# A change to a kernel

A Trainium2 kernel in Tile for eight cores. Each change is traced through the code before it is run; then its result is given, and at the end why.

## The inputs

From the reference program:

~~~python
D_MODEL = 1024
BATCH = 1
SEQ = 512
DEPTH = 1
CHUNK = 64
D_BRANCH = D_MODEL // 2
D_CONV = D_BRANCH
CONV_WIDTH = 3
D_RWKV = D_BRANCH
RWKV_HEAD_DIM = 64
RWKV_HEADS = D_RWKV // RWKV_HEAD_DIM
DECAY_LORA = 64
AICL_LORA = 64
GATE_LORA = 128
MEM_LEN = 256
MEM_HEADS = 4
D_MEM = D_BRANCH
MEM_HEAD_DIM = D_MEM // MEM_HEADS
N_BRANCH = 3
D_IN_PROJ = 3 * D_CONV + 3 * D_RWKV + D_MEM
N_GROUPS = 8
EXPERTS_PER_GROUP = 8
N_EXPERTS = N_GROUPS * EXPERTS_PER_GROUP
TOP_K = 2
D_EXPERT = 512
ROUTE_BLOCK = 128
NORM_EPS = 1e-6
GN_EPS = 64e-5
kernel_name = "hybrid_conv_rwkv7_memxattn_hmoe_block"
~~~

The reference program's inputs, by name, type and shape, before any split over the cores:

~~~text
x: bfloat16 [1, 512, 1024]
mem: bfloat16 [1, 256, 1024]
g_mix: bfloat16 [1, 1024]
g_mem: bfloat16 [1, 1024]
w_in: bfloat16 [1, 1024, 3584]
conv_w: bfloat16 [1, 512, 3]
mu_rkv: bfloat16 [1, 3, 512]
mu_wag: bfloat16 [1, 3, 1024]
w_lora1: bfloat16 [1, 1024, 64]
w_lora2: bfloat16 [1, 64, 512]
w0: bfloat16 [1, 512]
a_lora1: bfloat16 [1, 1024, 64]
a_lora2: bfloat16 [1, 64, 512]
a0: bfloat16 [1, 512]
g_lora1: bfloat16 [1, 1024, 128]
g_lora2: bfloat16 [1, 128, 512]
k_k: bfloat16 [1, 512]
k_a: bfloat16 [1, 512]
r_k: bfloat16 [1, 8, 64]
ln_x_w: bfloat16 [1, 512]
ln_x_b: bfloat16 [1, 512]
w_kv_mem: bfloat16 [1, 1024, 1024]
w_branch: bfloat16 [1, 3, 512, 1024]
w_gate: bfloat16 [1, 1024, 3072]
b_gate: bfloat16 [1, 3072]
w_o: bfloat16 [1, 1024, 1024]
g_ffn: bfloat16 [1, 1024]
w_router_group: bfloat16 [1, 1024, 8]
b_router_group: bfloat16 [1, 8]
w_router_expert: bfloat16 [1, 1024, 64]
b_router_expert: bfloat16 [1, 64]
w_exp_gate: bfloat16 [1, 64, 1024, 512]
w_exp_up: bfloat16 [1, 64, 1024, 512]
w_exp_down: bfloat16 [1, 64, 512, 1024]
g_final: bfloat16 [1024]
~~~

## The kernel

This version passes the check below. Parts that the changes do not touch are left out, as marked.

~~~python
import numpy as np
import ml_dtypes
import concourse.bass as bass
import concourse.tile as tile
from concourse import mybir
F32 = mybir.dt.float32
BF = mybir.dt.bfloat16
F16 = mybir.dt.float16
U32 = mybir.dt.uint32
I32 = mybir.dt.int32
ALU = mybir.AluOpType
ACTF = mybir.ActivationFunctionType
AX = mybir.AxisListType
GRP = [list(range(8))]
ALL8 = ("core_a", "core_b", "hbm")
CAP = 48
NS = 8 * CAP
NF = 11
NFF = 4
EOFF = [0, 8, 16, 24, 32, 40, 124, 136, 144, 159, 167.25, 56, 64, 90, 98, 106, 114, 48, 82] + [0, 8, 16, 24, 32]
KDEC = float(np.exp(-0.5))
def input_shard_spec():
    return {
        "w_lora1": (None, None, ALL8),
        "a_lora1": (None, None, ALL8),
        "g_lora1": (None, None, ALL8),
        "w_lora2": (None, None, ALL8),
        "a_lora2": (None, None, ALL8),
        "g_lora2": (None, None, ALL8),
        "w0": (None, ALL8),
        "a0": (None, ALL8),
        "k_k": (None, ALL8),
        "k_a": (None, ALL8),
        "ln_x_w": (None, ALL8),
        "ln_x_b": (None, ALL8),
        "mu_rkv": (None, None, ALL8),
        "r_k": (None, ALL8, None),
        "conv_w": (None, ALL8, None),
        "w_branch": (None, None, None, ALL8),
        "w_exp_gate": (None, ALL8, None, None),
        "w_exp_up": (None, ALL8, None, None),
        "w_exp_down": (None, ALL8, None, None),
    }
def _const_f32():
    s = np.arange(128)[:, None] % 64
    t = np.arange(64)[None, :]
    ident = np.eye(128)
    mu_s = s < t
    mu_i = s <= t
    ml = s > t
    iota = np.broadcast_to(np.arange(128)[None, :], (128, 128))
    cent = np.concatenate([np.eye(64) - 1.0 / 64, np.zeros((64, 64))])
    return np.concatenate([ident, mu_s, mu_i, ml, iota, cent], axis=1).astype(np.float32)
def _const_bf():
    p = np.arange(128)
    u = (p[:, None] < p[None, :]).astype(np.float32)
    ones = np.ones((128, 128), np.float32)
    return np.concatenate([np.eye(128), u, ones], axis=1).astype(ml_dtypes.bfloat16)
class InOrder:
    def __init__(self, tc, eng, dma=False):
        self.tc, self.eng, self.dma = tc, eng, dma
    def __getattr__(self, name):
        f = getattr(self.eng, name)
        def call(*a, **k):
            r = f(*a, **k)
            if self.dma or "dma_start" not in name:
                self.tc.keep_in_program_order(r)
            return r
        return call
def kernel(tc, ins, outs, dbg=None):
    nc = tc.nc
    V, A, T, P = InOrder(tc, nc.vector), InOrder(tc, nc.scalar), InOrder(tc, nc.tensor), InOrder(tc, nc.gpsimd)
    SP = InOrder(tc, nc.sync, True)
    out = outs[0]
    pid = nc.sync.partition_id()
    hv = {}
    def tap(name, ap):
        if dbg is not None and name in dbg:
            SP.dma_start(out=dbg[name], in_=ap)
    cf_d = nc.inline_tensor(_const_f32(), name="cst_f32")
    cb_d = nc.inline_tensor(_const_bf(), name="cst_bf")
    row = np.zeros((8, 12), np.float32)
    for c in range(8):
        row[c, 0:8] = c * 8 + np.arange(8) + 1
        row[c, 8] = c
    row_d = nc.inline_tensor(row, name="cst_row")
    fa_d = nc.dram_tensor("fa_rows", [1024, 1024], BF)
    from contextlib import ExitStack
    es = ExitStack()
    with es:
        cp = es.enter_context(tc.tile_pool(name="const", bufs=1))
        pp = es.enter_context(tc.psum_pool(name="psum", bufs=8))
        gp = es.enter_context(tc.tile_pool(name="glob", bufs=1))
        bp = es.enter_context(tc.tile_pool(name="big", bufs=1))
        def ps(shape, dt=F32, name="ps"):
            return pp.tile(shape, dt, tag="ps", name=name, bufs=5)
        def pf(shape, dt=F32, name="pf"):
            return pp.tile(shape, dt, tag="pf", name=name, bufs=2)
        def pg1(shape, dt=F32, name="pg"):
            return pp.tile(shape, dt, tag="pg", name=name, bufs=1)
        def at(kb, shape, dt, name):
            return bp.tile(shape, dt, name=name, offset=int(kb * 1024))
        mixes = ExitStack()
        mp = mixes.enter_context(tc.tile_pool(name="mix", bufs=1))
        def mt(shape, dt, name, **kw):
            return mp.tile(shape, dt, name=name, **kw)
        def f5(slot, shape, dt, name):
            return at(136 + 2.0625 * slot, shape, dt, name)
        def ff(shape, dt, name):
            return mp.tile(shape, dt, name=name, tag="ff", bufs=NFF)
        def warm(n, rhs, k):
            pw_ = pg1([128, 512])
            for _ in range(n):
                T.matmul(pw_[:, 0:rhs.shape[1]], identb[0:k, :], rhs, start=True, stop=True)
        wu = at(0, [128, 512], BF, "wu")
        V.memset(wu[:], 0.0)
        pwu = pf([128, 512])
        for _ in range(9):
            T.matmul(pwu[:], wu[:, 0:128], wu[:], start=True, stop=True)
        cb = cp.tile([128, 384], BF, name="cb")
        A.dma_start(out=cb[:], in_=cb_d[:])
        identb = cb[:, 0:128]
        ustrict = cb[:, 128:256]
        onesb = cb[:, 256:384]
        x_sb = at(106, [128, 4, 1024], BF, "x_sb")
        xv = ins["x"][0].rearrange("(tt p) d -> p tt d", p=128)
        SP.dma_start(out=x_sb[:, 0, :], in_=xv[:, 0, :])
        SP.dma_start(out=x_sb[:, 1, :], in_=xv[:, 1, :])
        SP.dma_start(out=x_sb[:, 2, :], in_=xv[:, 2, :])
        SP.dma_start(out=x_sb[:, 3, :], in_=xv[:, 3, :])
        gm = mt([128, 8], BF, "gm")
        A.dma_start(out=gm[:], in_=ins["g_mix"][0].rearrange("(p k) -> p k", k=8))
        muw = mt([128, 3, 8], BF, "muw")
        A.dma_start(out=muw[:], in_=ins["mu_wag"][0].rearrange("i (p k) -> p i k", k=8))
        l1 = mt([128, 8, 32], BF, "l1")
        P.dma_start(out=l1[:, :, 0:8], in_=ins["w_lora1"][0].rearrange("(p k) c -> p k c", k=8))
        P.dma_start(out=l1[:, :, 8:16], in_=ins["a_lora1"][0].rearrange("(p k) c -> p k c", k=8))
        P.dma_start(out=l1[:, :, 16:32], in_=ins["g_lora1"][0].rearrange("(p k) c -> p k c", k=8))
        cf = cp.tile([128, 512], F32, name="cf")
        ident = cf[:, 0:128]
        maskMQ = cf[:, 128:256]
        maskL = cf[:, 256:320]
        iota = cf[:, 320:448]
        cent = cf[0:64, 448:512]
        w_in = at(122, [128, 8, 256], BF, "w_in")
        w_inb = at(126, [128, 8, 256], BF, "w_inb")
        wv = ins["w_in"][0].rearrange("(p k) c -> p k c", k=8)
        def load_win(i):
            blk = [3, 4, 5, 0, 1, 2][i]
            w = w_inb if i >= 4 else w_in
            SP.dma_start(out=w[:, :, 64 * (i % 4):64 * (i % 4) + 64], in_=wv[:, :, bass.ds(pid * 64 + 512 * blk, 64)])
        hq = (pid // 2) * 128
        rmask = f5(6, [64, 512], F32, "rmask")
        small = mt([128, 16], BF, "small")
        V.memset(small[:], 0.0)
        vec = lambda ap: ap.rearrange("(p o) -> p o", o=1)
        load_win(0)
        load_win(1)
        mus = mt([64, 3], BF, "mus")
        SP.dma_start(out=mus[:], in_=ins["mu_rkv"][0].rearrange("i c -> c i"))
        SP.dma_start(out=small[64:128, 0:1], in_=vec(ins["k_k"][0]))
        load_win(2)
        load_win(3)
        SP.dma_start(out=small[0:64, 0:1], in_=vec(ins["w0"][0]))
        SP.dma_start(out=small[0:64, 1:2], in_=vec(ins["a0"][0]))
        SP.dma_start(out=small[0:64, 8:9], in_=vec(ins["k_a"][0]))
        l2 = mt([64, 2, 64], BF, "l2")
        SP.dma_start(out=l2[:, 0, :], in_=ins["w_lora2"][0])
        SP.dma_start(out=l2[:, 1, :], in_=ins["a_lora2"][0])
        mem_sb = at(90, [128, 2, 1024], BF, "mem_sb")
        w_kv = at(84, [128, 8, 256], BF, "w_kv")
        SP.dma_start(out=mem_sb[:], in_=ins["mem"][0].rearrange("(t p) d -> p t d", p=128))
        gmm = mt([128, 8], BF, "gmm")
        SP.dma_start(out=gmm[:], in_=ins["g_mem"][0].rearrange("(p k) -> p k", k=8))
        kvv = ins["w_kv_mem"][0].rearrange("(p k) c -> p k c", k=8)
        SP.dma_start(out=w_kv[:, :, 0:128], in_=kvv[:, :, bass.ds(hq, 128)])
        SP.dma_start(out=w_kv[:, :, 128:256], in_=kvv[:, :, bass.ds(hq + 512, 128)])
        P.memset(rmask[:], 1.0)
        P.memset(rmask[:].rearrange("p (c t) -> p c t", t=64)[:, :, 0:1], 0.0)
        gl2 = mt([128, 64], BF, "gl2")
        P.dma_start(out=gl2[:], in_=ins["g_lora2"][0])
        P.dma_start(out=small[0:64, 4:5], in_=vec(ins["r_k"][0, 0]))
        P.dma_start(out=small[0:64, 5:8], in_=ins["conv_w"][0])
        w_rt = gp.tile([128, 8, 72], BF, name="w_rt")
        b_rt = gp.tile([64, 72], BF, name="b_rt")
        gff = gp.tile([128, 8], BF, name="gff")
        gfin = gp.tile([128, 1024], BF, name="gfin")
        crow = gp.tile([128, 12], F32, name="crow")
        exw = {}
        pend = [(e, m) for e in range(8) for m in range(3)]
        def gate(w, g):
            w0_ = w[0:1]
            while len(w0_.shape) > 2:
                w0_ = w0_[:, 0]
            P.tensor_copy(w0_[:, 0:1], g)
        def load_experts(n, g=None):
            for i in range(n):
                if not pend:
                    return
                e, m = pend.pop(0)
                w = at(EOFF[3 * e + m], [128, 4, 1024] if m == 2 else [128, 8, 512], BF, f"wx{e}{m}")
                if g is not None:
                    gate(w, g)
                if m < 2:
                    SP.dma_start(out=w[:], in_=ins["w_exp_up" if m else "w_exp_gate"][0, e].rearrange("(p k) f -> p k f", k=8))
                else:
                    SP.dma_start(out=w[:], in_=ins["w_exp_down"][0, e].rearrange("(k p) f -> p k f", p=128))
                exw[e, m] = w
        mhalf = cp.tile([128, 8], F32, name="mhalf")
        V.memset(mhalf[:], -0.5)
        def rsq(o, i):
            n, f = o.shape
            P.tensor_tensor(o, i, mhalf[0:n, 0:f], op=ALU.pow)
        xT = at(114, [128, 8, 512], BF, "xT")
        ssq = mt([128, 4], F32, "ssq")
        rst = mt([128, 4], F32, "rst")
        rsth = mt([128, 2, 4], BF, "rsth")
        l1s = at(130, [128, 8, 128], BF, "l1s")
        pmg = mt([128, 2, 3, 8], F32, "pmg")
        gmf = mt([128, 8], F32, "gmf")
        V.tensor_copy(gmf[:], gm[:])
        gmb3 = gmf[:].unsqueeze(1).to_broadcast([128, 3, 8])
        V.tensor_tensor(pmg[:, 1, :, :], muw[:], gmb3, op=ALU.mult)
        V.tensor_tensor(pmg[:, 0, :, :], gmb3, pmg[:, 1, :, :], op=ALU.subtract)
        l1t = f5(2, [128, 8, 64], F32, "l1t")
        for i, (c0, c1) in enumerate([(0, 8), (8, 16), (16, 32)]):
            w = c1 - c0
            for q in range(2):
                P.tensor_tensor(l1t[:, :, 32 * q + c0:32 * q + c1], l1[:, :, c0:c1],
                                pmg[:, q, i, :].unsqueeze(2).to_broadcast([128, 8, w]), op=ALU.mult)
        for tt in range(4):
# ... lines 232 to 244 left out
        def gx_h(kt):
            A.mul(gxh[:, kt, :], xT[:, kt, :], gmf[:, kt:kt + 1])
        def gx_l(eng, kt):
            if eng is P:
                gxt = f5(7 + kt % 2, [128, 512], F32, "gxt")
                P.tensor_tensor(gxt[:], xT[:, kt, :], gmf[:, kt:kt + 1].to_broadcast([128, 512]), op=ALU.mult)
                P.tensor_tensor(gxl[:, kt, :], gxt[:], gxh[:, kt, :], op=ALU.subtract)
                return
            eng.scalar_tensor_tensor(gxl[:, kt, :], xT[:, kt, :], gmf[:, kt:kt + 1], gxh[:, kt, :], op0=ALU.mult, op1=ALU.subtract)
# ... lines 254 to 259 left out
        def bcast_rows(o, hl, n):
            for tt in range(o.shape[1] // 128):
                for h in range(2):
                    T.matmul(o[:, tt * 128:(tt + 1) * 128], hl[:, h, tt:tt + 1].to_broadcast([128, n]), identb, start=(h == 0), stop=(h == 1))
        pl = ps([128, 512])
        for kt in range(8):
            T.matmul(pl[:], l1s[:, kt, :], xT[:, kt, :], start=(kt == 0), stop=(kt == 7))
            if kt == 1:
                bcast_rows(pbc[:], rsth, 128)
        rbc = mt([128, 512], F32, "rbc")
        A.copy(rbc[:], pbc[:])
        gx_l(V, 1)
        ls = f5(0, [128, 513], F32, "ls")
        V.memset(ls[:, 0:1], 0.0)
        V.tensor_tensor(ls[:, 1:513], pl[:], rbc[:], op=ALU.mult)
        lp = f5(1, [32, 512], F32, "lp")
        lq = f5(2, [32, 512], F32, "lq")
# ... lines 277 to 286 left out
        P.tensor_copy(gmmf[:], gmm[:])
        def wk_split(k0):
            k_ = slice(k0, k0 + 2)
            t_ = slice(k0 % 4, k0 % 4 + 2)
            P.tensor_tensor(wkt[:, t_, :], w_kv[:, k_, :], gmmf[:, k_].unsqueeze(2).to_broadcast([128, 2, 256]), op=ALU.mult)
            P.tensor_copy(wkh[:, k_, :], wkt[:, t_, :])
            P.tensor_tensor(w_kv[:, k_, :], wkt[:, t_, :], wkh[:, k_, :], op=ALU.subtract)
# ... lines 294 to 302 left out
        for kt in (2, 3, 6, 7):
            gx_l(V, kt)
        def mm8(o, wfn, lo, ks=range(8), cols=slice(0, 512)):
            src = gxl if lo else gxh
            for kt in ks:
                T.matmul(o, wfn(kt), src[:, kt, cols], start=(kt == 0 and not lo), stop=(lo and kt == 7))
        mx = at(98, [128, 8, 256], BF, "mx")
        mss = mt([128, 2], F32, "mss")
        mssh = mt([128, 2, 4], BF, "mssh")
        def f_msq(tt):
            junk = ff([128, 1024], BF, "junkm")
            A.activation(junk[:], mem_sb[:, tt, :], ACTF.Square, accum_out=mss[:, tt:tt + 1])
        def f_mt(kg):
            pt = pf([128, 2, 256], BF)
            for ki in range(2):
                kt = 2 * kg + ki
                for tt in range(2):
                    T.transpose(pt[:, ki, tt * 128:(tt + 1) * 128], mem_sb[:, tt, :].rearrange("t (p k) -> t p k", k=8)[:, :, kt], identb)
            A.copy(mx[:, 2 * kg:2 * kg + 2, :], pt[:])
        g1t = mt([1, 1], F32, "g1t")
        P.tensor_copy(g1t[:], lw[0:1, 0:1])
        g1 = g1t[:]
        gate(w_inb, g1)
        load_win(4)
        load_win(5)
        SP.dma_start(out=w_inb[:, :, 128:256], in_=wv[:, :, bass.ds(hq + 3072, 128)])
        SP.dma_start(out=cf[:], in_=cf_d[:])
        w_br = at(78, [128, 3, 4, 128], BF, "w_br")
        w_gt = at(72, [128, 8, 3, 128], BF, "w_gt")
        lnwb = mt([128, 2, 64], BF, "lnwb")
        SP.dma_start(out=lnwb[:, 0, :], in_=ins["ln_x_w"][0].partition_broadcast(128))
        SP.dma_start(out=lnwb[:, 1, :], in_=ins["ln_x_b"][0].partition_broadcast(128))
        gtv = ins["w_gate"][0].rearrange("(p k) (n c) -> p k n c", k=8, n=3)
        gate(w_gt, g1)
        for n in range(3):
            SP.dma_start(out=w_gt[:, :, n, :], in_=gtv[:, :, n, bass.ds(pid * 128, 128)])
        bgt = mt([128, 3], BF, "bgt")
        bgv = ins["b_gate"][0].rearrange("(n c) -> c n", n=3)
        SP.dma_start(out=bgt[:], in_=bgv[bass.ds(pid * 128, 128), :])
        gate(w_br, g1)
        for n in range(3):
            SP.dma_start(out=w_br[:, n, :, :], in_=ins["w_branch"][0, n].rearrange("(k p) c -> p k c" if n == 2 else "(p k) c -> p k c", p=128))
        load_experts(6, g1)
        SP.dma_start(out=crow[:], in_=row_d[:][bass.ds(pid, 1), :].rearrange("o c -> (o c)").partition_broadcast(128))
        SP.dma_start(out=w_rt[:, :, 0:8], in_=ins["w_router_group"][0].rearrange("(p k) c -> p k c", k=8))
        SP.dma_start(out=w_rt[:, :, 8:72], in_=ins["w_router_expert"][0].rearrange("(p k) c -> p k c", k=8))
        SP.dma_start(out=b_rt[:, 0:8], in_=ins["b_router_group"][0].partition_broadcast(64))
        SP.dma_start(out=b_rt[:, 8:72], in_=ins["b_router_expert"][0].partition_broadcast(64))
        SP.dma_start(out=gff[:], in_=ins["g_ffn"][0].rearrange("(p k) -> p k", k=8))
        SP.dma_start(out=gfin[:], in_=ins["g_final"][:].partition_broadcast(128))
        w_os = [None, None]
        wov = ins["w_o"][0].rearrange("(k p) c -> p k c", p=128)
        def load_wo(i, kb, g=None):
            t_ = w_os[i] = at(kb, [128, 4, 1024], BF, f"w_o{i}")
            if g is not None:
                gate(t_, g)
            SP.dma_start(out=t_[:], in_=wov[:, 4 * i:4 * i + 4, :])
        load_wo(1, 48, g1)
        wk_split(0)
        wk_split(2)
        f_msq(0)
        f_msq(1)
        def f_mss():
            V.tensor_scalar(mss[:], mss[:], 1.0 / 1024, 1e-6, op0=ALU.mult, op1=ALU.add)
            rsq(mss[:], mss[:])
            P.tensor_copy(mssh[:, 0, 0:2], mss[:])
            P.tensor_tensor(mssh[:, 1, 0:2], mss[:], mssh[:, 0, 0:2], op=ALU.subtract)
        mbc = mt([128, 256], F32, "mbc")
        kT = at(174.25, [128, 256], F32, "kT")
        vm = at(134, [128, 2, 128], F32, "vm")
        pkv = [None] * 3
        def f_mbc():
            pmb = pf([128, 256])
            bcast_rows(pmb[:], mssh, 128)
            A.copy(mbc[:], pmb[:])
        def f_k(h):
            if h == 0:
                pkv[0] = pf([128, 256])
            w = (wkh, w_kv)[h]
            for kt in range(8):
                T.matmul(pkv[0][:], w[:, kt, 0:128], mx[:, kt, :], start=(h == 0 and kt == 0), stop=(h == 1 and kt == 7))
        def f_v(tt):
            if tt == 0:
                pkv[1] = pf([128, 2, 128])
            pvm = pkv[1][:, tt, :]
            for kt in range(8):
                for h, w in enumerate((wkh, w_kv)):
                    T.matmul(pvm, mx[:, kt, tt * 128:(tt + 1) * 128], w[:, kt, 128:256], start=(h == 0 and kt == 0), stop=(h == 1 and kt == 7))
        def f_kv():
            V.tensor_tensor(kT[:], pkv[0][:], mbc[:], op=ALU.mult)
            for tt in range(2):
                V.tensor_scalar(vm[:, tt, :], pkv[1][:, tt, :], mss[:, tt:tt + 1], None, op0=ALU.mult)
        sm = mt([128, 16], F32, "sm")
        V.tensor_copy(small[64:128, 2:3], mus[:, 1:2])
        V.tensor_copy(small[0:64, 2:3], mus[:, 0:1])
        V.tensor_copy(small[0:64, 3:4], mus[:, 2:3])
        V.tensor_copy(sm[:, 0:9], small[:, 0:9])
        V.tensor_scalar(sm[:, 9:11], sm[:, 2:4], -1.0, 1.0, op0=ALU.mult, op1=ALU.add)
        V.tensor_scalar(sm[:, 11:13], sm[:, 0:2], 0.5, None, op0=ALU.mult)
        V.tensor_scalar(sm[:, 13:14], sm[:, 8:9], 0.5, None, op0=ALU.mult)
        V.tensor_scalar(sm[:, 14:15], sm[:, 8:9], -0.5, 1.0, op0=ALU.mult, op1=ALU.add)
        l2f = mt([64, 2, 64], F32, "l2f")
        V.tensor_copy(l2f[:], l2[:])
        ones1 = mt([128, 1], F32, "ones1")
        V.memset(ones1[:], 1.0)
        RK = f5(0, [128, 513], F32, "RK")
        VB = at(159, [128, 513], F32, "VB")
        V.memset(RK[:, 0:1], 0.0)
        V.memset(VB[:, 0:1], 0.0)
        p1 = ps([128, 512])
        p2 = ps([128, 512])
        w1 = lambda kt: w_in[:, kt, 0:128]
        w2 = lambda kt: w_in[:, kt, 128:256]
        mm8(p1[:], w1, False)
        mm8(p2[:], w2, False)
        wth = f5(10, [64, 512], F32, "wth")
        A.activation(wth[:], lw[:], ACTF.Tanh)
        mm8(p1[:], w1, True, (0, 1, 4, 5, 2, 3, 6, 7))
        for kg in range(4):
            f_mt(kg)
        pw = ps([64, 512])
        T.matmul(pw[:], l2f[:, 0, :], wth[:], start=True, stop=True)
        pa = ps([64, 512])
        T.matmul(pa[:], l2f[:, 1, :], la[:], start=True, stop=True)
        mm8(p2[:], w2, True)
        V.tensor_tensor(RK[:, 1:513], p1[:], rbc[:], op=ALU.mult)
        rk0 = f5(7, [128, 512], F32, "rk0")
        A.mul(rk0[:], RK[:, 1:513], sm[:, 9:10])
        V.scalar_tensor_tensor(rk0[:], RK[:, 0:512], sm[:, 2:3], rk0[:], op0=ALU.mult, op1=ALU.add)
        rr = rk0[0:64, :]
        kk0 = rk0[64:128, :]
        kkr = f5(2, [128, 512], F32, "kkr")
        A.mul(kkr[64:128, :], kk0, sm[64:128, 0:1])
        logw = f5(1, [64, 512], F32, "logw")
        A.activation(logw[:], pw[:], ACTF.Tanh, bias=sm[0:64, 11:12], scale=0.5)
        V.tensor_scalar(logw[:], logw[:], -0.5 * KDEC, -0.5 * KDEC, op0=ALU.mult, op1=ALU.add)
        LL = ff([64, 512], F32, "LL")
        V.tensor_tensor_scan(LL[:], rmask[:], logw[:], 0.0, op0=ALU.mult, op1=ALU.add)
        ksq = f5(8, [128, 512], F32, "ksq")
        A.activation(ksq[64:128, :], kkr[64:128, :], ACTF.Square)
        ath = f5(10, [64, 512], F32, "ath")
        A.activation(ath[:], pa[:], ACTF.Tanh, bias=sm[0:64, 12:13], scale=0.5)
        pk = ps([128, 4])
        for tt in range(4):
            T.matmul(pk[:, tt:tt + 1], ksq[64:128, tt * 128:(tt + 1) * 128], ones1[64:128, :], start=True, stop=True)
        V.tensor_tensor(VB[:, 1:513], p2[:], rbc[:], op=ALU.mult)
        vv = f5(9, [64, 512], F32, "vv")
        A.mul(vv[:], VB[0:64, 1:513], sm[0:64, 10:11])
        kss = mt([128, 4], F32, "kss")
        kssh = mt([128, 2, 4], BF, "kssh")
        V.tensor_scalar(kss[:], pk[:], 1e-24, None, op0=ALU.max)
        rsq(kss[:], kss[:])
        wk_split(4)
        wk_split(6)
        f_mss()
        p3 = pg1([128, 512])
        w3 = lambda kt: w_inb[:, kt, 0:128]
        mm8(p3[:], w3, False)
        p4 = pf([128, 256])
        w4 = lambda kt: w_inb[:, kt, 128:256]
        v8 = lambda ap: ap.rearrange("p (c t) -> p c t", t=64)
        eL = mt([64, 8, 65], F32, "eL")
        V.memset(eL[:, :, 0:1], 1.0)
        A.activation(eL[:, :, 1:65], v8(LL[:]), ACTF.Exp)
        eN = f5(3, [64, 512], F32, "eN")
        A.activation(eN[:], LL[:], ACTF.Exp, scale=-1.0)
        kfac = f5(4, [64, 512], F32, "kfac")
        V.tensor_scalar(kfac[:], ath[:], sm[0:64, 13:14], sm[0:64, 14:15], op0=ALU.mult, op1=ALU.add)
        kt_ = f5(1, [64, 512], F32, "kt_")
        V.tensor_tensor(kt_[:], kk0, kfac[:], op=ALU.mult)
        V.tensor_copy(kssh[:, 0, :], kss[:])
        V.tensor_tensor(kssh[:, 1, :], kss[:], kssh[:, 0, :], op=ALU.subtract)
        pkb = ps([64, 512])
        bcast_rows(pkb[:], kssh, 64)
        mm8(p3[:], w3, True)
        def f_p4(i):
            mm8(p4[:], w4, i >= 2, range(4 * (i % 2), 4 * (i % 2) + 4), bass.ds(hv["T"], 256))
        kkn = f5(8, [64, 512], F32, "kkn")
        V.tensor_tensor(kkn[:], kkr[64:128, :], pkb[:], op=ALU.mult)
        bb = f5(0, [64, 512], F32, "bb")
        V.scalar_tensor_tensor(bb[:], ath[:], 1.0, kkn[:], op0=ALU.add, op1=ALU.mult)
        AR = at(167.25, [64, 4, 2, 128], F32, "AR")
        be = at(161.25, [64, 512], F32, "be")
        ka = at(163.25, [64, 512], F32, "ka")
        h4 = lambda ap: ap.rearrange("p (t h c) -> p t h c", h=2, c=64)
        e4 = eL[:].rearrange("p (t h) c -> p t h c", h=2)
        a4 = AR[:].rearrange("p t a (h c) -> p t a h c", h=2)
        V.tensor_tensor(ka[:], kt_[:], eN[:], op=ALU.mult)
        V.tensor_tensor(a4[:, :, 1], h4(rr), e4[:, :, :, 1:65], op=ALU.mult)
        V.scalar_tensor_tensor(vv[:], VB[0:64, 0:512], sm[0:64, 3:4], vv[:], op0=ALU.mult, op1=ALU.add)
        def ar_half(j0):
            js = slice(j0, j0 + 2)
            ts = slice(j0 * 128, j0 * 128 + 256)
            V.scalar_tensor_tensor(a4[:, js, 0], h4(kkn[:])[:, js], -1.0, e4[:, js, :, 0:64], op0=ALU.mult, op1=ALU.mult)
            V.scalar_tensor_tensor(be[:, ts], bb[:, ts], 0.5, eN[:, ts], op0=ALU.mult, op1=ALU.mult)
        ar_half(0)
        hv["T"] = (nc.tensor.partition_id() % 2) * 256
        ar_half(2)
        hv["V"] = (nc.vector.partition_id() % 2) * 256
        def split(name, src):
            yh = ff([src.shape[0], 2, src.shape[1]], BF, f"yh_{name}")
            A.copy(yh[:, 0, :], src)
            V.tensor_tensor(yh[:, 1, :], src, yh[:, 0, :], op=ALU.subtract)
            return yh
        def send_branch(name, yh, off, nk=4):
            ya = at(off, [128, nk, 2, 2048 // nk], BF, f"ya_{name}")
            st_ = ExitStack()
            cc = st_.enter_context(tc.collective(replica_groups=GRP, shared_outs=[ya[:]], sems=1))
            (s,) = cc.sems
            cc.remote_dma_broadcast_einops(ya[:].rearrange("p k h f -> p k (h f)"), yh[:].rearrange("p h f -> p (h f)"),
                                           remote_sem=s, repeat="R p f -> S (R p) f" if nk == 4 else "R p f -> S p R f", strict_dest=False)
            def finish():
                cc.wait_inc(s, 16, acquire=[ya[:]])
                st_.close()
            return ya, finish
        MNQ = at(106, [128, 4, 2, 2, 64], F32, "MNQ")
        TM = at(171.25, [128, 4, 3, 64], F32, "TM")
        PP = at(110, [128, 4, 128], F32, "PP0")
        Y = at(114, [128, 4, 64], F32, "Y0")
        X0 = at(116, [128, 4, 128], F32, "X0")
        R0 = [slice(0, 64), slice(64, 128)]
        q2s = []
        def tm_half(jj):
            q = ps([128, 2, 3, 64])
            for i, src in enumerate([vv, be, ka]):
                for ji in range(2):
                    j = 2 * jj + ji
                    if i:
                        T.transpose(q[:, ji, i, :], src[:, j * 128:(j + 1) * 128], ident[0:64, 0:64])
                    else:
                        T.matmul(q[:, ji, i, :], src[:, j * 128:(j + 1) * 128], cent, start=True, stop=True)
            A.copy(TM[:, 2 * jj:2 * jj + 2, :, :], q[:])
        def nv(j):
            for h in range(2):
                T.matmul(q2s[j][R0[h], 64:128], MNQ[R0[h], j, 1, 0, :], TM[R0[h], j, 0, :], start=True, stop=True)
            A.copy(X0[:, j, :], q2s[j][:, 0:128])
        def prep(j):
            q = ps([128, 2, 2, 64])
            for m, src in ((1, ka), (0, be)):
                for h in range(2):
                    c = 2 * j + h
                    T.matmul(q[R0[h], m, :, :], src[:, 64 * c:64 * c + 64], AR[:, j, :, 64 * h:64 * h + 64], start=True, stop=True)
            V.tensor_tensor(MNQ[:, j, :, :, :], q[:], maskMQ.rearrange("p (a t) -> p a t", a=2).unsqueeze(1).to_broadcast([128, 2, 2, 64]), op=ALU.mult)
            q = ps([128, 192])
            q2s.append(q)
            for h in range(2):
                c = 2 * j + h
                T.matmul(q[R0[h], 128:192], AR[:, j, 0, 64 * h:64 * h + 64], be[:, 64 * c:64 * c + 64], start=True, stop=True)
            T.transpose(q[:, 0:64], AR[:, j, 0, :], ident[0:64, 0:64])
            V.tensor_tensor(PP[:, j, 0:64], q[:, 128:192], maskL, op=ALU.mult)
            for r0 in R0:
                P.tensor_tensor(Y[r0, j, :], MNQ[r0, j, 0, 0, :], ident[r0, r0], op=ALU.add)
            if j:
                nv(j - 1)
        tm_half(0)
        rk = f5(10, [64, 512], F32, "rk")
        P.tensor_tensor(rk[:], rr, kt_[:], op=ALU.mult)
        f_p4(0)
        prep(0)
        cgu = ff([128, 512], F32, "cgu")
        V.tensor_tensor(cgu[:], p3[:], rbc[:], op=ALU.mult)
        f_p4(1)
        prep(1)
        cu = ff([64, 514], F32, "cu")
        V.memset(cu[:, 0:2], 0.0)
        V.tensor_tensor(cu[:, 2:514], cgu[0:64, :], cgu[64:128, :], op=ALU.mult)
        tm_half(1)
        cv = ff([64, 512], F32, "cv")
        A.mul(cv[:], cu[:, 2:514], sm[0:64, 7:8])
        f_p4(2)
        prep(2)
        V.scalar_tensor_tensor(cv[:], cu[:, 1:513], sm[0:64, 6:7], cv[:], op0=ALU.mult, op1=ALU.add)
        f_p4(3)
        prep(3)
        nv(3)
        sg = f5(6, [128, 512], F32, "sg")
        A.activation(sg[:], lg[:], ACTF.Tanh, scale=0.5)
        from collections import deque
        fills = deque()
        def fill(n=1):
            for _ in range(n):
                if fills:
                    fills.popleft()()
        yac_ = [None]
        def f_conv():
            V.scalar_tensor_tensor(cv[:], cu[:, 0:512], sm[0:64, 5:6], cv[:], op0=ALU.mult, op1=ALU.add)
        def f_conv2():
            V.tensor_tensor(cv[:], cv[:], VB[64:128, 1:513], op=ALU.mult)
            tap("yc", cv[:])
            yhc = split("c", cv[:])
            yac_[0] = send_branch("c", yhc, 90)
        qT = at(165.25, [128, 256], F32, "qT")
        def f_q():
            V.tensor_tensor(qT[:], p4[:], rbc[:, bass.ds(hv["V"], 256)], op=ALU.mult)
        g_t = mt([128, 4, 64], F32, "g_t")
        add_g = mt([128, 4, 64], F32, "add_g")
        lnf = mt([128, 2, 64], F32, "lnf")
        gl2f = mt([128, 64], F32, "gl2f")
        bon = mt([128, 4], F32, "bon")
        ys = mt([128, 4, 64], F32, "ys")
        P.tensor_copy(gl2f[:], gl2[:])
        P.tensor_copy(lnf[:], lnwb[:])
        def f_bonus():
            pb = ps([128, 4])
            for tt in range(4):
                T.matmul(pb[:, tt:tt + 1], rk[:, tt * 128:(tt + 1) * 128], sm[0:64, 4:5], start=True, stop=True)
            V.tensor_copy(bon[:], pb[:])
            pvr = ps([128, 4, 64])
            for j in range(4):
                T.transpose(pvr[:, j, :], vv[:, j * 128:(j + 1) * 128], ident[0:64, 0:64])
            A.copy(ys[:], pvr[:])
            A.activation(sg[:], sg[:], ACTF.Copy, bias=0.5, scale=0.5)
        def f_gt():
            pg = ps([128, 4, 64])
            for tt in range(4):
                T.matmul(pg[:, tt, :], sg[:, tt * 128:(tt + 1) * 128], gl2f[:], start=True, stop=True)
            A.copy(g_t[:], pg[:])
            P.tensor_tensor(add_g[:], ys[:], bon[:].unsqueeze(2).to_broadcast([128, 4, 64]), op=ALU.mult)
            P.tensor_tensor(add_g[:], add_g[:], lnf[:, 1, :].unsqueeze(1).to_broadcast([128, 4, 64]), op=ALU.add)
            P.tensor_tensor(add_g[:], add_g[:], g_t[:], op=ALU.mult)
            P.tensor_tensor(g_t[:], g_t[:], lnf[:, 0, :].unsqueeze(1).to_broadcast([128, 4, 64]), op=ALU.mult)
        SC = 128 ** -0.5
        pT = at(132, [128, 2, 256], F32, "pT")
        mx8 = mt([128, 12], F32, "mx8")
        scs = [None, None]
        pes = [None, None]
        def f_sc(hh):
            sc = scs[hh] = pf([128, 2, 256])
            m2_ = slice(2 * hh, 2 * hh + 2)
            for i in range(2):
                tt = 2 * hh + i
                T.matmul(sc[:, i, :], qT[:, tt * 128:(tt + 1) * 128], kT[:], start=True, stop=True)
            V.tensor_reduce(mx8[:, m2_], sc[:], axis=AX.X, op=ALU.max)
            V.tensor_scalar(mx8[:, m2_], mx8[:, m2_], -SC, None, op0=ALU.mult)
            pe = pes[hh] = ff([128, 2, 256], F32, "pe")
            for i in range(2):
                tt = 2 * hh + i
                A.activation(pe[:, i, :], sc[:, i, :], ACTF.Exp, bias=mx8[:, tt:tt + 1], scale=SC, accum_out=mx8[:, 4 + tt:5 + tt])
        def f_pT(hh):
            pe = pes[hh]
            V.reciprocal(mx8[:, 8 + 2 * hh:10 + 2 * hh], mx8[:, 4 + 2 * hh:6 + 2 * hh])
            for i in range(2):
                tt = 2 * hh + i
                P.tensor_tensor(pe[:, i, :], pe[:, i, :], mx8[:, 8 + tt:9 + tt].to_broadcast([128, 256]), op=ALU.mult)
            def rest():
                ptp = pf([128, 2, 256])
                for i in range(2):
                    for m in range(2):
                        T.transpose(ptp[:, m, i * 128:(i + 1) * 128], pe[:, i, m * 128:(m + 1) * 128], ident)
                A.copy(pT[:, :, hh * 256:(hh + 1) * 256], ptp[:])
            return rest
        rests = [None, None]
        def f_pTa(hh):
            rests[hh] = f_pT(hh)
        def f_pTb(hh):
            rests[hh]()
        yam_ = [None]
        def f_out():
            po = pf([128, 256])
            for m in range(2):
                T.matmul(po[:], vm[:, m, :], pT[:, m, :], start=(m == 0), stop=(m == 1))
            if dbg is not None:
                tap_m = f5(8, [64, 512], F32, "tap_m")
                A.copy(tap_m[:], po[:])
                tap("ym", tap_m[:])
            yhm = split("m", po[:])
            yac_[0][1]()
            yam_[0] = send_branch("m", yhm, 98, 8)
# ... lines 671 to 673 left out
        def f_gate(n, part):
            if part == 0:
                pgt_[0] = (pf if n == 2 else pg1)([128, 512])
            pgt = pgt_[0]
            mm8(pgt[:], lambda kt: w_gt[:, kt, n, :], part >= 2, range(4 * (part % 2), 4 * (part % 2) + 4))
            if part == 3:
                A.copy(gth[:, n, :], pgt[:])
                P.tensor_tensor(gth[:, n, :], gth[:, n, :], rbc[:], op=ALU.mult)
        def f_gtanh(n):
            A.activation(gth[:, n, :], gth[:, n, :], ACTF.Tanh, bias=hb_g[:, n:n + 1], scale=0.5)
        z = mt([128, 512], F32, "z")
        def proj(n, ya, first):
            ppj = pf([128, 512])
            for k in range(8 if n == 2 else 0):
                for h in range(2):
# ... lines 689 to 701 left out
        L = lambda f, *a: fills.append(lambda: f(*a))
# ... lines 703 to 706 left out
        PT = MNQ[:, :, 0, 0, :]
        load_experts(2)
        for lev in range(6):
            PN = at([112, 110][lev % 2], [128, 4, 128], F32, f"PP{lev + 1}")
            YN = at([114, 115][lev % 2], [128, 4, 64], F32, f"Y{lev + 1}") if lev else Y
# ... lines 712 to 732 left out
            PP = PN
            PT = PP[:, :, 64:128]
            Y = YN
        XP = at(112, [128, 4, 128], F32, "XF")
# ... lines 737 to 748 left out
        xh = at(81, [64, 1024], BF, "xh")
        SP.dma_start(out=xh[:], in_=ins["x"][0][bass.ds(pid * 64, 64), :])
        load_experts(2)
        GHS = at(118, [64, 3, 8, 64], F32, "GHS")
# ... lines 753 to 761 left out
        RT = f5(9, [64, 4, 2, 64], F32, "RT")
        pq_ = [None, None]
        def f_rt(h):
            pq = ps([64, 4, 64])
            for j in range(4):
                T.matmul(pq[:, j, :], XP[R0[h], j, 0:64], MNQ[R0[h], j, 0, 1, :], start=True, stop=True)
            V.tensor_tensor(RT[:, :, h, :], pq[:], AR[:, :, 1, 64 * h:64 * h + 64], op=ALU.add)
        def f_py():
            py = ps([128, 4, 64])
            for h in range(2):
                r0 = R0[h]
                for j in range(4):
                    T.matmul(py[r0, j, :], MNQ[r0, j, 0, 1, :], XP[r0, j, 64:128], start=True, stop=False)
                    T.matmul(py[r0, j, :], MNQ[r0, j, 1, 1, :], TM[r0, j, 0, :], start=False, stop=True)
            A.copy(ys[:], py[:])
# ... lines 777 to 780 left out
        S = [None, GHS[:, 1, 0, :]]
# ... lines 782 to 826 left out
        ppr = proj(1, yar, None)
        warm(16, yar[:, 0, 0, :], 128)
        zr_ = z[:].rearrange("p (s t) -> p s t", t=64)
        ztr = f5(8, [128, 512], F32, "ztr")
# ... lines 831 to 845 left out
        gffe = gp.tile([128, 8], F32, name="gffe")
# ... lines 847 to 878 left out
        XA = at(72, [128, 4, 1024], BF, "XA")
        inf = gp.tile([128, 4, 8], F32, name="inf")
# ... lines 881 to 883 left out
        xcc.remote_dma_broadcast_einops(XA[:], hs[:], remote_sem=xs0, repeat="R p f -> S (R p) f", strict_dest=False)
        warm(12, w_os[0][:, 0, 0:512], 128)
        info = mt([64, 8], F32, "info")
        rt8 = mt([64, 8], F32, "rt8")
        ri8 = mt([64, 8], U32, "ri8")
        V.memset(info[:, 6:8], 0.0)
        V.max(rt8[:], lg_[:, 0:8])
# ... lines 891 to 902 left out
        re8 = mt([64, 8], F32, "re8")
        rei = mt([64, 8], U32, "rei")
        V.max(re8[:], sel[:])
        V.tensor_tensor(gw[:, 2:3], re8[:, 1:2], re8[:, 0:1], op=ALU.subtract)
# ... lines 907 to 923 left out
        wp = es.enter_context(tc.tile_pool(name="work", bufs=1, reuse_waits="tile"))
        gcol = inf[:, :, 0:1].rearrange("p k o -> p (k o)")
        own = wp.tile([128, 4], F32, name="own")
        V.tensor_tensor(own[:], gcol, crow[:, 8:9].to_broadcast([128, 4]), op=ALU.is_equal)
        ownb = wp.tile([128, 4], BF, name="ownb")
# ... lines 929 to 933 left out
        infb = wp.tile([128, 4, 16], BF, name="infb")
        V.tensor_copy(infb[:, :, 0:8], inf[:])
        V.tensor_tensor(infb[:, :, 8:16], inf[:], infb[:, :, 0:8], op=ALU.subtract)
        grk = wp.tile([128, 4], F32, name="grk")
        V.scalar_tensor_tensor(grk[:], prk[:], 1.0, own[:], op0=ALU.add, op1=ALU.mult)
        V.tensor_scalar(grk[:], grk[:], -1.0, None, op0=ALU.add)
        Gm = wp.tile([128, 4, 128], BF, name="Gm")
        V.tensor_tensor(Gm[:], iota.unsqueeze(1).to_broadcast([128, 4, 128]), grk[:].unsqueeze(2).to_broadcast([128, 4, 128]), op=ALU.is_equal)
        warm(5, cb[:], 128)
        pgi = ps([128, 16])
        for k in range(4):
            T.matmul(pgi[:], Gm[:, k, :], infb[:, k, :], start=(k == 0), stop=(k == 3))
        xg = wp.tile([128, 1024], BF, name="xg")
        def xg_half(h):
            q = ps([128, 128, 4])
            h4_ = slice(4 * h, 4 * h + 4)
            for k in range(4):
                T.matmul(q[:], Gm[:, k, :], XA[:, k, :].rearrange("t (p k) -> t p k", k=8)[:, :, h4_], start=(k == 0), stop=(k == 3))
            xv_ = xg[:].rearrange("t (p k) -> t p k", k=8)[:, :, h4_]
            if h:
                A.copy(xv_[:, 0:64], q[:, 0:64])
                V.tensor_copy(xv_[:, 64:128], q[:, 64:128])
            else:
                A.copy(xv_, q[:])
        xg_half(0)
        gi = wp.tile([128, 8], F32, name="gi")
        V.tensor_copy(gi[:], pgi[:, 0:8])
        V.tensor_tensor(gi[:], gi[:], pgi[:, 8:16], op=ALU.add)
        m1 = wp.tile([128, 8], F32, name="m1")
        m2 = wp.tile([128, 8], F32, name="m2")
        mkf = wp.tile([128, 8], F32, name="mkf")
        mk = wp.tile([128, 8], BF, name="mk")
# ... lines 966 to 971 left out
        erk = wp.tile([128, 8], F32, name="erk")
        V.scalar_tensor_tensor(erk[:], pre[:], 1.0, mkf[:], op0=ALU.add, op1=ALU.mult)
        V.tensor_scalar(erk[:], erk[:], -1.0, None, op0=ALU.add)
        Sm = wp.tile([128, 8, CAP], BF, name="Sm")
        V.tensor_tensor(Sm[:], iota[:, 0:CAP].unsqueeze(1).to_broadcast([128, 8, CAP]),
                        erk[:].unsqueeze(2).to_broadcast([128, 8, CAP]), op=ALU.is_equal)
        xg_half(1)
        warm(2, cb[:], 128)
        Sf = Sm[:].rearrange("p e c -> p (e c)")
        xe = wp.tile([128, 8, NS], BF, name="xe")
        def xe_part(c0, c1):
            for kg in range(4):
                q = (pf if c0 and kg < 2 else ps)([128, 2, c1 - c0])
                for i in range(2):
                    kt = 2 * kg + i
                    T.matmul(q[:, i, :], xg[:].rearrange("t (p k) -> t p k", k=8)[:, :, kt], Sf[:, c0:c1], start=True, stop=True)
                A.mul(xe[:, 2 * kg, c0:c1], q[:, 0, :], gffe[:, 2 * kg:2 * kg + 1])
                V.tensor_scalar(xe[:, 2 * kg + 1, c0:c1], q[:, 1, :], gffe[:, 2 * kg + 1:2 * kg + 2], None, op0=ALU.mult)
        xe_part(0, 2 * CAP)
        xe_part(2 * CAP, 5 * CAP)
        yT = wp.tile([128, 8, NS], BF, name="yT")
        hids = {}
        def gate_up(e):
# ... lines 995 to 1001 left out
            th = wp.tile([128, 4, CAP], F32, name="th", bufs=2)
            A.activation(th[:], pgu[:, 0, :, :], ACTF.Tanh, scale=0.5)
            V.scalar_tensor_tensor(th[:], th[:], 1.0, pgu[:, 0, :, :], op0=ALU.add, op1=ALU.mult)
            hid = wp.tile([128, 4, CAP], BF, name="hid", bufs=2)
            V.tensor_tensor(hid[:], th[:], pgu[:, 1, :, :], op=ALU.mult)
            hids[e] = hid
        def down(e):
            wd, hid = exw[e, 2], hids[e]
            pd = ps([128, 8, CAP])
            for m in range(8):
                for ft in range(4):
                    T.matmul(pd[:, m, :], wd[:, ft, m * 128:(m + 1) * 128], hid[:, ft, :], start=(ft == 0), stop=(ft == 3))
            A.copy(yT[:, :, e * CAP:(e + 1) * CAP], pd[:])
# ... lines 1015 to 1017 left out
        wx = wp.tile([128, 8], F32, name="wx")
        V.tensor_scalar(m1[:], m1[:], gi[:, 3:4], None, op0=ALU.mult)
        V.scalar_tensor_tensor(wx[:], m2[:], gi[:, 4:5], m1[:], op0=ALU.mult, op1=ALU.add)
        Sw = wp.tile([128, 8, CAP], BF, name="Sw")
        P.tensor_tensor(Sw[:], Sm[:], wx[:].unsqueeze(2).to_broadcast([128, 8, CAP]), op=ALU.mult)
        Dg = wp.tile([128, 128], BF, name="Dg")
        V.tensor_scalar(Dg[:], ident, gi[:, 5:6], None, op0=ALU.mult)
        mg = wp.tile([128, 4, 8], F32, name="mg")
        mgb = wp.tile([128, 4, 8], BF, name="mgb")
# ... lines 1027 to 1029 left out
        idx = wp.tile([128, 4], U32, name="idx")
        C = wp.tile([128, 3, 128], BF, name="C")
        def combine_prep():
# ... lines 1033 to 1041 left out
            for h in range(2):
                q = pf([128, 512])
                T.matmul(q[:], Dg[:], xg[:, h * 512:(h + 1) * 512], start=True, stop=False)
                pcs.append(q)
            V.tensor_tensor(mg[:], pra[:], mg[:], op=ALU.mult)
            idf = wp.tile([128, 4], F32, name="idf")
# ... lines 1048 to 1051 left out
        def combine_t(s3):
            if s3 == 0:
                Ysl[0] = at(40, [128, 3, 1024], BF, 'Ysl')
            q = ps([128, 1024], BF)
            for m in range(8):
                T.transpose(q[:, m * 128:(m + 1) * 128], yT[:, m, s3 * 128:(s3 + 1) * 128], identb)
            A.copy(Ysl[0][:, s3, 0:512], q[:, 0:512])
            V.tensor_copy(Ysl[0][:, s3, 512:1024], q[:, 512:1024])
        def combine_m(s3):
            for h in range(2):
                T.matmul(pcs[h][:], C[:, s3, :], Ysl[0][:, s3, h * 512:(h + 1) * 512], start=False, stop=(s3 == 2))
        flag = wp.tile([128, 1], U32, name="flag")
        mE = wp.tile([128, 2, 4, 64], BF, name="mE")
        def mark_experts():
            for i in range(2):
                V.tensor_tensor(mE[:, i, :, :], iota[:, 1:65].unsqueeze(1).to_broadcast([128, 4, 64]),
                                inf[:, :, 1 + i:2 + i].to_broadcast([128, 4, 64]), op=ALU.is_equal)
        def count_slots():
            pc = pg1([128, 72])
            for k in range(4):
                for i in range(2):
                    T.matmul(pc[:, 0:64], onesb, mE[:, i, k, :], start=(k == 0 and i == 0), stop=False, skip_group_check=True)
            for k in range(4):
                T.matmul(pc[:, 64:72], onesb, mgb[:, k, :], start=False, stop=(k == 3), skip_group_check=True)
            fl = wp.tile([128, 73], F32, name="fl")
            V.tensor_scalar(fl[:, 0:64], pc[:, 0:64], CAP + 0.5, None, op0=ALU.is_gt)
            V.tensor_scalar(fl[:, 64:72], pc[:, 64:72], 128.5, None, op0=ALU.is_gt)
            V.tensor_reduce(fl[:, 72:73], fl[:, 0:72], axis=AX.X, op=ALU.max)
            V.tensor_copy(flag[:], fl[:, 72:73])
# ... lines 1081 to 1102 left out
        vf = wp.tile([128, 512], BF, name="vf")
        fs = wp.tile([128, 4], F32, name="fs")
# ... lines 1105 to 1178 left out
        with branch.Else():
            for k in range(4):
                ot = at(136 + 2 * k, [128, 1024], BF, f"ot{k}")
                P.indirect_dma_start(out=ot[:], out_offset=None, in_=fa_d[:],
                                     in_offset=bass.IndirectOffsetOnAxis(ap=idx[:, k:k + 1], axis=0),
                                     bounds_check=1023, oob_is_err=False)
                (SP if k % 2 == 0 else A).dma_start(out=ov[:, k, :], in_=ot[:])
~~~

## The check

Each version is built for the chip and then run in the instruction-level simulator with its race detector on. The run must end, and the outputs must be finite and agree with the reference within bounds. A version can fail by a data race, a semaphore race, a deadlock, NaN or inf, wrong values, a read of memory that it has not written, or a refusal by the build. The simulator fills memory that was never written with NaN and refuses most reads of bytes that still belong to an earlier tile. Tile gives a tile its slot at its first write; tiles of one tag take their slots in the order in which the code first writes them, while other ready work may be reordered; a deadlock over slots is found when the kernel is built.

## Change 1, to the kernel above

~~~diff
--- before.py
+++ after.py
@@ -73,7 +73,7 @@
     SP = InOrder(tc, nc.sync, True)
     out = outs[0]
     pid = nc.sync.partition_id()
-    hv = {}
+    hv = {"T": (nc.tensor.partition_id() % 2) * 256}
     def tap(name, ap):
         if dbg is not None and name in dbg:
             SP.dma_start(out=dbg[name], in_=ap)
@@ -115,7 +115,7 @@
         wu = at(0, [128, 512], BF, "wu")
         V.memset(wu[:], 0.0)
         pwu = pf([128, 512])
-        for _ in range(9):
+        for _ in range(5):
             T.matmul(pwu[:], wu[:, 0:128], wu[:], start=True, stop=True)
         cb = cp.tile([128, 384], BF, name="cb")
         A.dma_start(out=cb[:], in_=cb_d[:])
@@ -359,7 +359,6 @@
             SP.dma_start(out=t_[:], in_=wov[:, 4 * i:4 * i + 4, :])
         load_wo(1, 48, g1)
         wk_split(0)
-        wk_split(2)
         f_msq(0)
         f_msq(1)
         def f_mss():
@@ -418,8 +417,6 @@
         wth = f5(10, [64, 512], F32, "wth")
         A.activation(wth[:], lw[:], ACTF.Tanh)
         mm8(p1[:], w1, True, (0, 1, 4, 5, 2, 3, 6, 7))
-        for kg in range(4):
-            f_mt(kg)
         pw = ps([64, 512])
         T.matmul(pw[:], l2f[:, 0, :], wth[:], start=True, stop=True)
         pa = ps([64, 512])
@@ -452,13 +449,12 @@
         kssh = mt([128, 2, 4], BF, "kssh")
         V.tensor_scalar(kss[:], pk[:], 1e-24, None, op0=ALU.max)
         rsq(kss[:], kss[:])
-        wk_split(4)
-        wk_split(6)
+        for k0 in (2, 4, 6):
+            wk_split(k0)
         f_mss()
         p3 = pg1([128, 512])
         w3 = lambda kt: w_inb[:, kt, 0:128]
         mm8(p3[:], w3, False)
-        p4 = pf([128, 256])
         w4 = lambda kt: w_inb[:, kt, 128:256]
         v8 = lambda ap: ap.rearrange("p (c t) -> p c t", t=64)
         eL = mt([64, 8, 65], F32, "eL")
@@ -475,6 +471,11 @@
         pkb = ps([64, 512])
         bcast_rows(pkb[:], kssh, 64)
         mm8(p3[:], w3, True)
+        for kg in range(4):
+            f_mt(kg)
+            warm(1, cb[:], 128)
+        warm(2, cb[:], 128)
+        p4 = pf([128, 256])
         def f_p4(i):
             mm8(p4[:], w4, i >= 2, range(4 * (i % 2), 4 * (i % 2) + 4), bass.ds(hv["T"], 256))
         kkn = f5(8, [64, 512], F32, "kkn")
@@ -496,7 +497,6 @@
             V.scalar_tensor_tensor(a4[:, js, 0], h4(kkn[:])[:, js], -1.0, e4[:, js, :, 0:64], op0=ALU.mult, op1=ALU.mult)
             V.scalar_tensor_tensor(be[:, ts], bb[:, ts], 0.5, eN[:, ts], op0=ALU.mult, op1=ALU.mult)
         ar_half(0)
-        hv["T"] = (nc.tensor.partition_id() % 2) * 256
         ar_half(2)
         hv["V"] = (nc.vector.partition_id() % 2) * 256
         def split(name, src):
~~~

### Trace

1. The diff, hunk by hunk.
 - `hv` now starts with "T", a TensorE register value taken at the top.
 - The warm-up loop over `pwu` (tag "pf") goes from 9 matmuls to 5.
 - `wk_split(2)` leaves its place after `wk_split(0)`.
 - The `f_mt` loop (tag "pf", transposes into `mx`) leaves its place after `mm8(p1..., True, ...)`.
 - `wk_split(2)` joins 4 and 6 in a loop before `f_mss()`.
 - The `p4 = pf(...)` call moves down.
 - After `mm8(p3[:], w3, True)` come four rounds of `f_mt(kg)` and `warm(1, cb[:], 128)`, then `warm(2, cb[:], 128)`, then the `p4` call.
 - The old `hv["T"]` assignment goes.

2. `hv["T"]`: `f_p4` reads it when called, first after `tm_half(0)`, and the dict now has it from the start. `hv["V"]` is still set before `f_q` runs. The value is 0 or 256, so `bass.ds` covers columns inside 512. Nothing is missing here.

3. Warm-up: `pwu` is written by 5 matmuls with `start=True, stop=True` each, and no printed line reads it. Only the time spent changes.

4. `wk_split(2)`: `k_` = 2:4 and `t_` = 2:4 of `wkt`. The later calls use 0:2 (k0=4) and 2:4 (k0=6). All three steps run on P in program order, and `wkt[2:4]` written for k0=2 is consumed before k0=6 rewrites it. Could `wkh` or `w_kv` be read too early? Their printed readers `f_k` and `f_v` are only defined here; the queueing lines are partly left out, but the printed start of `fills` lies after `prep(3)`. This move closes.

5. `f_mt` moved: it reads `mem_sb`, loaded early, and writes `mx` at 98 KiB, 4 KiB long. The consumers of `mx` are the same `f_k` and `f_v`. Each `pt` is [128, 2, 256] BF, 1 KiB per partition, within a bank. With two "pf" slots, the third `pt` waits for the first `A.copy`, which needs only transposes already issued. The `p4` slot is taken at `f_p4(0)`, after `pt` 2 has been copied. No cycle from this tag.

6. The operands of `warm(1, cb[:], 128)`: `rhs` is [128, 384] BF in SBUF, the stationary is `identb[0:128, :]`, and the output `pw_[:, 0:384]` is 1536 bytes of a bank. These are legal for TensorE.

7. The tag of `warm`: `pw_ = pg1([128, 512])`, and `pg1` has `tag="pg", bufs=1`. `p3 = pg1([128, 512])` is under the same tag. `p3` is first written by `mm8(p3[:], w3, False)` and last by `mm8(p3[:], w3, True)`, just before the new loop. Is `p3` finished with by then? Its reader is `V.tensor_tensor(cgu[:], p3[:], rbc[:], op=ALU.mult)`, and that line stands after `prep(0)`, far below the loop. So `p3` holds the only "pg" slot until `cgu` is done.

8. First trip, kg=0: two tile positions of transposes per kt go to `pt`, then the `warm` matmul needs the "pg" slot. It must wait for the release of `p3`, hence for `cgu` on V. `T` is an `InOrder` wrapper, so every later T instruction stays behind this matmul: the remaining `f_mt`, `tm_half(0)`, `f_p4(0)` and `prep(0)`.

9. Can V reach `cgu` without T? V is also wrapped in `InOrder`. Before `cgu` V has `kkn`, `bb`, `ka`, `a4`, `vv`, both `ar_half` calls; these rest on `pkb`, whose matmuls precede the loop, so they run. Then `prep(0)` puts on V the multiply `V.tensor_tensor(MNQ[:, j, ...], q[:], maskMQ...)`. Its `q` is written by `T.matmul(q[R0[h], m, :, :], ...)` of `prep(0)`, queued behind the warm matmul. The second V line, `PP[:, j, 0:64]` from `q[:, 128:192]`, has the same need.

10. The cycle: warm (kg=0) waits for `cgu` to free the slot; `cgu` stands behind the `MNQ` multiply of j=0; the multiply waits for the `prep(0)` matmuls; those stand behind warm. A "pg" count of 1 leaves no second slot, and no reordering is allowed on T or V. Trips kg=1 to 3 and `warm(2)` are never reached. The ScalarE queue cannot help, since it does not read `p3`.

11. Weighing: the moves of `wk_split`, `f_mt` and `hv` stand. The single "pg" slot asked for by `warm` while `p3` is unread gives a circular wait on every schedule, which should be found when the slots are assigned, before any value is computed. The forecast is a deadlock.

Verdict before the run: it deadlocks (chance of passing: 3 in 100).

### Result

The version deadlocked.

~~~text
concourse.bass_interp.DeadlockException: Deadlock detected!
Tile ya_c_790 (needed by I-791, InstRemoteDMABroadcastHostgenTriggerAnt from kernel.py::510) is waiting for a slot of tag 'offset=92160 bytes=8192 bufs=1 align_bytes=32' of pool 'big' (bufs=1); live tiles on the bytes of that tag's free slots: mem_sb_155.
Tile pg_513 (needed by I-514, InstMatmult from kernel.py::65) is waiting for a slot of tag 'pg' (without tag= or offset=, a tile's tag is its name) of pool 'psum' (bufs=1); all of that tag's slots are held by pg_470.
Tile wx20_688 (needed by I-689, InstDMACopy from kernel.py::65) is waiting for a slot of tag 'offset=126976 bytes=8192 bufs=1 align_bytes=32' of pool 'big' (bufs=1); live tiles on the bytes of that tag's free slots: w_inb_138.
If the tiles on a line above must be live at the same time, raise bufs= for their tag or give some of them another tag.
If tiles on the same bytes must be live at the same time, give one of them other bytes, for example with offset= or a larger ring window.
Core 0, ins I-516, InstMatmult from kernel.py::65 deadlocked waiting for instruction I-514, InstMatmult from kernel.py::65 to start in instruction I-516
Core 0, ins I-517, InstMatmult from kernel.py::65 deadlocked waiting for instruction I-516, InstMatmult from kernel.py::65 to start in instruction I-517
Core 0, ins I-520, InstTensorCopy from kernel.py::65 deadlocked waiting for instruction I-518, InstMatmult from kernels/tile_own_7e518
~~~

## Trying a fix

Steps 7 to 10 hold: pg_470 is `p3` on the single "pg" slot, and pg_513 (I-514) is the tile of the first new `warm`. The `ya_c_790` and `wx20_688` waits, on `mem_sb_155` and `w_inb_138`, follow: their readers `f_mt` and `f_p4` stand behind it. The last line is cut.

~~~diff
--- before.py
+++ after.py
@@ -109,6 +109,6 @@
         def ff(shape, dt, name):
             return mp.tile(shape, dt, name=name, tag="ff", bufs=NFF)
-        def warm(n, rhs, k):
-            pw_ = pg1([128, 512])
+        def warm(n, rhs, k, mk=pg1):
+            pw_ = mk([128, 512])
             for _ in range(n):
                 T.matmul(pw_[:, 0:rhs.shape[1]], identb[0:k, :], rhs, start=True, stop=True)
@@ -474,6 +474,6 @@
         for kg in range(4):
             f_mt(kg)
-            warm(1, cb[:], 128)
-        warm(2, cb[:], 128)
+            warm(1, cb[:], 128, pf)
+        warm(2, cb[:], 128, pf)
         p4 = pf([128, 256])
         def f_p4(i):
~~~

The new warm matmuls take "pf" slots, so none waits for `p3`. Both "pf" slots turn over: a warm tile has no reader and ends with its matmul, and each `pt` ends with an `A.copy` that needs only earlier transposes. `p4` comes last and lives as before. The 8 banks stay 5 + 2 + 1. The remaining risk is a left-out line that keeps a "pf" tile live here, or another fault behind the deadlock; both look small. Chance of passing: 90 in 100.

The patched version passed the check.

The pass confirms that the deadlock is gone with all moves and warm-ups kept; the patched version was not run on a chip. It cures the fault. "their readers `f_mt` and `f_p4` stand behind it" is false for `f_mt(0)`, which precedes the first `warm`.

## Why change 1 failed

The deciding rule comes from the code and the message: a tile of a tag with `bufs=1` can be written only once the earlier tile's last use, read or write, is through, and `InOrder` lets no later T or V instruction pass a waiting one. In the passing kernel the printed `warm` calls stand after `cgu`, so `p3` was already read when they asked for "pg".

On a chip. The build stops while the instructions are being ordered, so no program exists and nothing reaches a chip.

The trace in hindsight. Steps 7 to 10 decided it, and the message bears out step 8 in naming tag 'pg' and a matmul as the waiter.

Step 9 is false in "these rest on `pkb`" if it speaks of operands: `kkn`, `bb` and both `ar_half` calls do, but `ka` takes `kt_` and `eN`, the `a4` line takes `rr` and `e4`, and `vv` takes `VB`. Those three only stand behind `kkn` in V's order. None of these waits on `warm`, so the circle stands.

Step 4 leaned on partly left-out queueing lines. The patched version keeps the moves of steps 2 to 5 and passes with them together; no run tested one of them alone.

To carry over. When a call that allocates from a tag is put at a new place, check whether earlier tiles with a use still to come hold all of that tag's slots there (with one slot, a single such tile is enough), and whether the uses that would free a slot wait, through in-order queues or data, on work behind the new call.
